# A change to a kernel

A Trainium2 kernel in raw Bass. Each change is traced through the code before it is run; then its result is given, and at the end why.

## The inputs

From the reference program:

~~~python
D_MODEL = 1024
BATCH = 1
SEQ = 256
DEPTH = 2
D_FF = 2816
NORM_EPS = 1e-6
NSA_HEADS = 8
NSA_KV_HEADS = 2
NSA_GROUP = NSA_HEADS // NSA_KV_HEADS
NSA_HEAD_DIM = 64
CMP_BLOCK = 32
CMP_STRIDE = 16
SEL_BLOCK = 64
SEL_TOPK = 16
WINDOW = 512
Q_BLOCK = 128
ROPE_THETA = 10000.0
FORCE_SCORE = 1e4
SSD_HEADS = 16
SSD_HEAD_DIM = 64
SSD_D_INNER = SSD_HEADS * SSD_HEAD_DIM
SSD_GROUPS = 2
SSD_STATE = 128
SSD_CONV = 4
SSD_CHUNK = 128
SSD_NORM_EPS = 1e-5
RWKV_HEAD_DIM = 64
RWKV_HEADS = D_MODEL // RWKV_HEAD_DIM
DECAY_LORA = 64
AAA_LORA = 64
GATE_LORA = 160
RWKV_GN_EPS = 64e-5
N_EVEN = (DEPTH + 1) // 2
N_ODD = DEPTH // 2
NSA_Q_W = NSA_HEADS * NSA_HEAD_DIM
NSA_KV_W = NSA_KV_HEADS * NSA_HEAD_DIM
SSD_XBC = SSD_D_INNER + 2 * SSD_GROUPS * SSD_STATE
IN_SPLITS = (NSA_Q_W, NSA_KV_W, NSA_KV_W, NSA_KV_W, NSA_KV_W, NSA_KV_W, NSA_KV_W,
             NSA_HEADS * 3, SSD_D_INNER, SSD_XBC, SSD_HEADS)
IN_WIDTH = sum(IN_SPLITS)
MIX_OUT_WIDTH = NSA_Q_W + SSD_D_INNER
def setup_inputs(seed=0):
    out = dict(first_inputs(seed))
    for name, value in second_inputs(seed + 1).items():
        if name != "x":
            out[name + "_2"] = value
    return out
def setup_inputs(seed=0):
    import zlib
    import numpy as np
    out = dict(_drawn_inputs(seed))
    spreads = {}
    factors = {'a_cmp_pe_k': 8.0,
     'a_cmp_pe_v': 8.0,
     'c_w1': 8.0,
     'c_w2': 8.0,
     'c_ln_b': 3.984,
     'norm_g_2': 6.185,
     'lam_q2_2': 8.0,
     'subln_g_2': 8.0,
     'final_g_2': 2.672}
    for name, (base, spread) in spreads.items():
        noise = np.random.default_rng([zlib.crc32(name.encode()), seed]).standard_normal(out[name].shape)
        drawn = base * np.exp(spread * noise) if base else spread * noise
        out[name] = __import__('jax').numpy.asarray(drawn.astype(out[name].dtype))
    for name, factor in factors.items():
        out[name] = (out[name] * factor).astype(out[name].dtype)
    return out
~~~

## The kernel

This version passes the check below. Parts that the changes do not touch are left out, as marked.

~~~python
import numpy as np
import concourse.bass as bass
from concourse import mybir
from contextlib import ExitStack
F32 = mybir.dt.float32
ALU = mybir.AluOpType
ACT = mybir.ActivationFunctionType
AX = mybir.AxisListType.X
P = 128
S = 256
T = S // P
D = 1024
KD = D // P
# ... lines 14 to 24 left out
SH = 16
# ... lines 26 to 39 left out
def constants():
# ... lines 41 to 62 left out
    tok = i[:, None, None] + P * np.arange(T)[None, :, None]
# ... lines 64 to 83 left out
        at = self.top if start is None else start
# ... lines 85 to 87 left out
def plan_weights(d):
    plan, at = [], {}
# ... lines 90 to 94 left out
        at[key] = len(plan)
# ... lines 96 to 100 left out
    for layer in range(2):
        ffn(("ffn", 2 * layer), d["ffn1_w_gate"][layer], d["ffn1_w_up"][layer], d["ffn1_w_down"][layer])
        if layer == 0:
# ... lines 104 to 113 left out
            plan.append([(P, (0, 256), (KD, 24), wk[:, :, GL0:GL0 + 24]), (P, (24, 256), (KD, 16), wk[:, :, DT0:DT0 + 16])])
            plan.append([((64 * i, 64 * i + 64), 0, (32, 64), d[n][0].rearrange("(l d) e -> d l e", d=64))
                         for i, n in enumerate(("a_cmp_w1_k", "a_cmp_w1_v"))])
            for c in range(6):
                plan.append([wide(w, XBC0 + 256 * c)])
            for c in range(4):
                plan.append([wide(w, Z0 + 256 * c)])
            at["mixer_out"] = len(plan)
            for c in range(6):
                plan.append([tall(d["ab_w_out"][0], 2 * c)])
        else:
            at["rwkv"] = len(plan)
            square = lambda n: [[wide(d[n][0], 256 * c)] for c in range(4)]
            k_part, r_part = square("c_w_k"), square("c_w_r")
            plan += k_part[:3]
            plan.append([(P, 0, (KD, 64), d["c_w1"][0].rearrange("(k p) n -> p k n", p=P)),
                         (P, 512, (KD, 64), d["c_a1"][0].rearrange("(k p) n -> p k n", p=P))])
            plan.append([(64, 0, (1, D), d["c_w2"][0].rearrange("p (o n) -> p o n", o=1)),
                         ((64, P), 0, (1, D), d["c_a2"][0].rearrange("p (o n) -> p o n", o=1))])
            plan.append(k_part[3])
# ... lines 134 to 141 stand in the diff
        ffn(("ffn", 2 * layer + 1), d["ffn2_w_gate"][layer], d["ffn2_w_up"][layer], d["ffn2_w_down"][layer])
    for layer in range(2):
        at[("hybrid", layer)] = len(plan)
        for c in (0, 2, 4, 1, None, 3, 5, 8, 10, 12, 9, 11, 13, 6, 7, 14, 15):
            plan.append([wide(d["w_in_2"][layer], 4096, 8) if c is None else wide(d["w_in_2"][layer], 256 * c)])
        at[("hybrid_out", layer)] = len(plan)
        for c in range(4):
            plan.append([tall(d["w_out_2"][layer], 2 * c)])
    return plan, at
def model_kernel(nc, d, out, stop=None):
    ctx = ExitStack()
    with ctx:
        def sb(name, shape):
# ... lines 155 to 158 left out
        x = sb("x", [P, T, D])
        xm = sb("xm", [META, D])
        hT = sb("hT", [P, KD, L2])
        gains = sb("gains", [P, 12, D])
# ... lines 163 to 165 left out
        small = sb("small", [P, 512])
        arena = sb("arena", [P, 18656])
        more = sb("more", [P, 2048])
        ps = ctx.enter_context(nc.psum_tensor("ps", [P, 8, 512], F32))
        def const(name, rows=P):
            o, n = CONST[name]
            return cst[0:rows, o:o + n]
        ident, ones = const("ident"), const("ones")
# ... lines 174 to 184 left out
        slot_used = sem("slot_used")
        stage_done = sem("stage_done")
        to_dve, dve_out = sem("to_dve"), sem("dve_out")
        to_act, act_out = sem("to_act"), sem("act_out")
# ... lines 189 to 194 left out
        plan, at = plan_weights(d)
# ... lines 196 to 203 left out
        def step_end(eng, turn):
            eng.drain().then_inc(stage_done, 1)
# ... lines 206 to 218 left out
        def group(o, pairs, frees=0):
            for i, (l, r) in enumerate(pairs):
                last = nc.tensor.matmul(o, l, r, start=(i == 0), stop=(i == len(pairs) - 1))
                if i == 0 and frees:
                    last.then_inc(slot_used, int(frees))
            return last
        def bank_d(n):
            return ps[:, (n - 1) % 4, :]
        def bank_a(n):
            return ps[:, 4 + (n - 1) % 4, :]
        def slot8(n, w=256):
            return ring[:, n % NSLOT, 0:KD * w].rearrange("p (k n) -> p k n", k=KD)
        def slot2(n):
            return ring[:, n % NSLOT, :].rearrange("p (c n) -> p c n", c=2)
        def take_slot(pe, n):
            pe.wait_ge(slot_in[n % NSLOT], slot_value[n])
        def load_slot(sp, n):
            if n >= NSLOT:
                sp.wait_ge(slot_used, n - NSLOT + 1)
# ... lines 238 to 287 left out
        def x_norm_act(act, t, first=False):
# ... lines 289 to 291 left out
            nc.scalar.activation(x_ss[:, t:t + 1], x_ss[:, t:t + 1], ACT.Sqrt, scale=1.0 / D, bias=eps1).then_inc(x_rooted, 1)
# ... lines 293 to 296 left out
        def meta_norm_act(act, new):
# ... lines 298 to 300 left out
            nc.scalar.activation(m_ss, m_ss, ACT.Sqrt, scale=1.0 / D, bias=eps1[0:META]).then_inc(m_rooted, 1)
# ... lines 302 to 331 left out
        def y_dve(dve, t, post, gain):
            z = xn[:, t, :]
            dve.wait_ge(y_done, dve_y())
            nc.vector.tensor_tensor(z[:, 512:1024], ps[:, 2 * t + 1, :], gains[:, gain, 512:1024], ALU.mult).then_inc(y_z, 1)
            y_bias_dve(dve, t, 0, post)
            nc.vector.tensor_tensor(z[:, 0:512], ps[:, 2 * t, :], gains[:, gain, 0:512], ALU.mult).then_inc(y_z, 1)
# ... lines 338 to 349 left out
        def hybrid_end_act(act, col):
            nc.scalar.preload_act_table(ACT.Sqrt)
            if col is None:
# ... lines 353 to 358 left out
                nc.scalar.activation(x_ss[:, 1:2], y_ss[:, 1:2], ACT.Sqrt, scale=1.0 / D, bias=y_bias[:, 0:1]).then_inc(x_rooted, 1)
# ... lines 360 to 379 left out
        def hybrid_final_dve(dve):
# ... lines 381 to 393 left out
            nc.vector.tensor_scalar(y_bias[:, 0:1], y_ss[:, 0:1], 1.0 / D, 1e-6, ALU.mult, ALU.add).then_inc(y_bias_in, 1)
# ... lines 395 to 397 left out
        def product_pe(pe, s0, nk, lag, lhs, meta=False, ready=lambda k: None, amid=lambda: None, final=False, ahead=0, banks=lambda: None):
            def rows(t, k, halves=(0, 1)):
# ... lines 400 to 411 left out
            for k in range(nk - lag):
# ... lines 413 to 417 left out
                if k % 2 == 1:
                    m.then_inc(slot_used, 1)
            for t in tiles:
# ... lines 421 to 426 left out
                for k in range(nk - lag, nk):
# ... lines 428 to 434 left out
                    if t == T - 1 and k % 2 == 1 and k < nk - 1:
                        m.then_inc(slot_used, 1)
                m.then_inc(y_done, 1)
            pe.drain().then_inc(slot_used, 1)
# ... lines 439 to 461 left out
        def ffn_pe(pe, call, between):
# ... lines 463 to 469 left out
            def direct(t):
                for w in range(2):
                    take_slot(pe, s0 + w)
                    for i in range(2):
                        for k in range(KD):
                            m = nc.tensor.matmul(ps[:, 4 + w, 256 * i + P * t:256 * i + P * (t + 1)], slot8(s0 + w)[:, k, i * P:(i + 1) * P],
                                                 hT[:, k, h_cols(t)], start=(k == 0), stop=(k == KD - 1))
                            if t == 1 and w == 1 and i == 0 and k == 0:
                                m.then_inc(slot_used, 1)
                    if t == 1:
                        m.then_inc(gu_done, 1)
            def raw_first(q):
# ... lines 482 to 485 left out
                for w in range(2):
                    take_slot(pe, n + w)
                    first, m = product(gu_a[:, w, 0], w_part(n + w, 0, 0), h_part(0, 0))
                    if w == 0 and q > 1:
                        first.then_inc(slot_used, 1)
# ... lines 491 to 497 left out
            def mixed_first(q):
                n, u = s0 + 2 * q, 10 * call + q - 1
                gu_a, gu_b = gu_banks(q)
                for i, v in ((1, 0), (2, 1), (3, 2)):
                    pe.wait_ge(h_sums, 4 * call + i)
                    for w in range(2):
# ... lines 504 to 506 left out
                        if q == 1 and i == 1 and w == 0:
                            first.then_inc(slot_used, 1)
# ... lines 509 to 626 left out
        def ffn_dve(dve, call, post_col, gain, meta, b1=6, early=lambda dve, part: None):
# ... lines 628 to 670 left out
            g0, g1 = gains[:, gain, 0:512], gains[:, gain, 512:1024]
# ... lines 672 to 722 left out
        def rows(v):
# ... lines 724 to 879 left out
        def mixer_pe(pe):
# ... lines 881 to 898 left out
            def turn_d():
                n = pe_d()
                if n > 4:
                    pe.wait_ge(dve_out, n - 4)
                return bank_d(n)
# ... lines 904 to 938 left out
            for l in range(32):
                for hs in (slice(0, 64), slice(64, P)):
                    m = nc.tensor.matmul(ps[hs, 6, 0:30], w1[hs, l, :], blk[hs, l, :, :], start=(l == 0), stop=(l == 31),
                                         skip_group_check=True)
# ... lines 943 to 946 left out
            for p in range(STEPS):
# ... lines 948 to 1000 left out
                if 0 <= u < len(UNITS):
# ... lines 1002 to 1008 left out
                    rows, half = slice(32 * j, 32 * j + 32), slice((j % 2) * 64, (j % 2) * 64 + 64)
# ... lines 1010 to 1045 left out
        def x_job_pe(pe, job):
            kind = job[0]
            if kind == "norm":
# ... lines 1049 to 1053 left out
                group(ps[:, 6, 0:S], [(ones, zr[:, 4 * g + i, :]) for i in range(4)]).then_inc(nm_ready, 1)
# ... lines 1055 to 1090 left out
            else:
# ... lines 1092 to 1095 left out
                for hh in range(2):
                    h = 2 * i + hh
                    rows, hs = slice(64 * hh, 64 * hh + 64), slice(64 * h, 64 * h + 64)
                    nc.tensor.matmul(b[rows, 0:P], xd[0][:, hs], seg[:, (2 * q) % 4, h % 4, :], start=True, stop=True, skip_group_check=True)
                    nc.tensor.matmul(b[rows, P:S], xd[1][:, hs], seg[:, (2 * q + 1) % 4, h % 4, :], start=True, stop=False,
                                     skip_group_check=True)
# ... lines 1102 to 1210 left out
        def mixer_dve(dve):
            n0 = dve_u.n
            dve_u.n += len(UNITS)
            def next_d():
                n = dve_d()
                dve.wait_ge(to_dve, n)
                return bank_d(n)
            def rope(raw, tmp, rotated, cos, sin):
                nc.vector.tensor_tensor(tmp, rotated, sin, ALU.mult).then_inc(dve_out, 1)
                dlink(dve, nc.vector.tensor_tensor(raw, raw, cos, ALU.mult))
                dve.wait_ge(dve_out, dve_d.n)
# ... lines 1222 to 1307 left out
            for p in range(STEPS):
# ... lines 1309 to 1331 left out
                if p == 1:
                    nc.vector.tensor_copy(kcmp, next_d()[:, 0:30]).then_inc(dve_out, 1)
                    nc.vector.tensor_copy(vcmp[:, :, :], next_d()[:, 0:P].rearrange("p (g n) -> p g n", g=2)).then_inc(dve_out, 1)
# ... lines 1335 to 1339 left out
                if p == 2:
                    dve.wait_ge(m_zero, 2)
                    madd = const("cmpadd").rearrange("p (t o n) -> p t o n", t=T, o=1).broadcast_to([P, T, 4, NCMP])
                    for g in range(2):
                        m = nc.vector.tensor_tensor(pcmp[:, :, 4 * g:4 * g + 4, 0:NCMP],
                                                    next_d()[:, 0:8 * NCMP].rearrange("p (t h n) -> p t h n", t=T, h=4), madd, ALU.add)
                        m.then_inc(dve_out, 1)
                    dve.wait_ge(dve_out, dve_d.n)
# ... lines 1348 to 1365 left out
                if 0 <= u < len(UNITS):
                    t, j = UNITS[u]
                    n, half = n0 + u + 1, slice((j % 2) * 64, (j % 2) * 64 + 64)
                    dve.wait_ge(o_ready, n)
                    nc.vector.tensor_copy(mA[half].rearrange("p (g k) n -> p g k n", g=2)[:, :, j // 2, t * P:(t + 1) * P],
                                          ps[half, 6, 0:2 * P].rearrange("p (g n) -> p g n", g=2)).then_inc(o_taken, 1)
# ... lines 1372 to 1401 left out
            pool.wait_ge(m_zero, 2)
            nc.gpsimd.memset(cid[:, :, :].rearrange("p h n -> p (h n)"), 0.0).then_inc(m_zero, 1)
        def wide8(o):
            return arena[:, o:o + 2048].rearrange("p (k n) -> p k n", k=KD)
        def grow(i):
            return gains[:, i:i + 2, :].rearrange("p a (k n) -> p (a k) n", n=S)
        def bytok(a):
            return a.rearrange("p k n -> p (k n)").rearrange("p (t n) -> p t n", t=T)
        def flat(a):
            return a.rearrange("p k n -> p (k n)")
        wa = [wide8(2048 * i) for i in range(9)]
        w_xx, w_r, w_k, w_ep, w_a, w_rk = wa[0], wa[3], wa[4], wa[6], wa[7], wa[8]
        w_kk, w_c, w_em = grow(0), grow(2), grow(10)
# ... lines 1415 to 1428 stand in the diff
        hflat = hT[:, :, :].rearrange("p k n -> p (k n)")[:, 0:2048]
        at64 = hflat.rearrange("p (h n) -> p h n", h=32)
        at0 = more[0:32, 1024:2048].rearrange("p (h n) -> p h n", h=32)
        m32 = more[:, 1024:2048].rearrange("p (h n) -> p h n", h=32)
        t64 = flat(w_em).rearrange("p (h n) -> p h n", h=32)
        m64 = flat(w_c).rearrange("p (h n) -> p h n", h=32)
        tts = [flat(wa[1 + t]).rearrange("p (h n) -> p h n", h=SH) for t in range(T)]
        ry = hflat.rearrange("p (t n) -> p t n", t=T)
        btk, ktk = arena[:, 12288:13312], arena[:, 13312:14336]
        s0bd = gains[:, 10, :].rearrange("p (j n) -> p j n", j=KD)
        gA = [(arena[:, 768 * b:768 * (b + 1)] if b < 2 else gains[:, 2:4, :].rearrange("p a n -> p (a n)")[:, 768 * (b - 2):768 * (b - 1)])
              .rearrange("p (h w n) -> p h w n", h=2, w=3) for b in range(4)]
        rhs_sb = [arena[:, 1536 + P * b:1536 + P * (b + 1)] for b in range(4)]
        u_sb = [gains[:, 3, 512 + P * b:512 + P * (b + 1)] for b in range(4)]
        yadd = [gains[:, 11, :], more[:, 0:1024]]
        yT = wa[4]
        bonus = small[:, 384:416].rearrange("p (t h) -> p t h", t=T)
        mid = small[:, 416:432].rearrange("p (k t) -> p k t", t=T)
        emid, eend = small[:, 432:440], small[:, 440:448]
# ... lines 1448 to 1458 left out
        job = {}
        def rwkv_pe(pe):
            s = at["rwkv"]
            def turn_a(*name):
                n = pe_a()
                if n > 4:
                    pe.wait_ge(act_out, n - 4)
                job[name] = n
                return n
            def turn_d(*name):
                n = pe_d()
                if n > 4:
                    pe.wait_ge(dve_out, n - 4)
                job[name] = n
                return n
            def norm_product(j):
                pe.wait_ge(act_out, job["k", j])
                n = turn_d("ss", j)
                group(bank_d(n)[:, 0:S], [(const("blockones"), w_c[:, j, :])]).then_inc(to_dve, 1)
            def pair_scores(p2):
                pe.wait_ge(ax_ready, 2 * p2 + 2)
                o = [bank_a(turn_a("x", p2, 0)), bank_d(turn_d("x", p2, 1)) if p2 == 3 else bank_a(turn_a("x", p2, 1))]
                for t in range(T):
                    tk = slice(t * P, (t + 1) * P)
                    for i in range(2):
                        for hh in range(2):
# ... lines 1485 to 1487 left out
                            if t == 1 and i == 1:
                                m.then_inc(to_dve if p2 == 3 and hh == 1 else to_act, 1)
# ... lines 1490 to 1493 left out
            for t in range(T):
                for c in range(KD):
                    pe.wait_ge(mix_ready, KD * t + c + 1)
                    for j in range(4):
                        m = nc.tensor.matmul(bank_a(first[j])[:, t * P:(t + 1) * P], slot8(s + j // 2)[:, c, (j % 2) * P:(j % 2 + 1) * P],
                                             (mix_0[:, c, :], MB[0][:, c, P:S])[t], start=(c == 0), stop=(c == KD - 1))
                        if t == 1 and c == KD - 1:
                            m.then_inc(to_act, 1)
# ... lines 1502 to 1504 left out
            def tile_product(name, j, slot, m_in, frees):
# ... lines 1506 to 1508 left out
                group(bank_a(n)[:, 0:S], [(slot8(slot)[:, c, (j % 2) * P:(j % 2 + 1) * P], m_in[:, c, :]) for c in range(KD)], frees)\
                    .then_inc(to_act, 1)
            def rate_product(j):
                n = [turn_a("sig", j, 0), turn_a("sig", j, 1)]
                for i in range(2):
                    nc.tensor.matmul(bank_a(n[i])[:, 0:S], ring[64 * i:64 * i + 64, S_W2 % NSLOT, j * P:(j + 1) * P],
                                     low[64 * i:64 * i + 64, :], start=True, stop=True).then_inc(to_act, 1)
# ... lines 1516 to 1523 left out
            for c in range(KD):
                for i in range(2):
# ... lines 1526 to 1528 left out
                    if c == 0 and i == 0:
                        m.then_inc(slot_used, 1)
            m.then_inc(to_act, 1)
# ... lines 1532 to 1534 left out
            pe.wait_ge(act_out, job["low",])
# ... lines 1536 to 1540 left out
            tile_product("k", 7, S_K3, MB[0], 0)
# ... lines 1542 to 1547 left out
            pe.wait_ge(mix_ready, 6 * KD)
            for j in range(4):
                r_product(j)
            pair_scores(0)
            r_product(4)
            pair_scores(1)
            r_product(5)
            pair_scores(2)
            r_product(6)
            pair_scores(3)
            r_product(7)
            take_slot(pe, S_G)
            pe.wait_ge(mix_ready, 7 * KD)
# ... lines 1561 to 1567 stand in the diff
                n = turn_a("v", c4)
                for t in range(T):
                    m = group(bank_a(n)[:, t * 256:(t + 1) * 256],
                              [(MB[4][:, c, t * P:(t + 1) * P], slot8(S_V + c4)[:, c, :]) for c in range(KD)], 1 - t)
                m.then_inc(to_act, 1)
            s = S_V + 4
            pe.wait_ge(sc_dve, 1)
            for t in range(T):
                n = turn_d("m32", t)
                for h in range(SH):
                    ch = SH * t + h
                    for g in range(2):
                        m = nc.tensor.matmul(bank_d(n)[64 * g + 32:64 * g + 64, 32 * h:32 * h + 32],
                                             at0[:, ch, :] if g == 0 else at64[64:96, ch, 32:64], t64[64 * g:64 * g + 32, ch, 0:32],
                                             start=True, stop=True, skip_group_check=True)
# ... lines 1583 to 1605 stand in the diff
                pe.wait_ge(dve_out, job["m32", t])
                n = turn_d("t32", t)
                for h in range(SH):
                    ch = SH * t + h
                    for g in range(2):
# ... lines 1611 to 1646 stand in the diff
                for j4 in range(2):
                    n = turn_a("yt", t, j4)
                    for j in range(4):
                        k = 4 * j4 + j
                        if k % 2 == 0:
                            pe.wait_ge(y_gn, 4 * t + k // 2 + 1)
                        m = nc.tensor.transpose(bank_a(n)[:, j * P:(j + 1) * P], ry[:, t, k * P:(k + 1) * P], ident)
                    m.then_inc(to_act, 1)
                if t == 0:
                    pe.wait_ge(dve_out, pe_d.n)
                for k in range(KD):
                    if k % 4 == 0:
                        pe.wait_ge(act_out, job["yt", t, k // 4])
# ... lines 1660 to 1663 left out
                    for h in range(2):
                        m = nc.tensor.matmul(ps[:, 2 * t + h, :], yT[:, k, t * P:(t + 1) * P], slot2(s + k // 2)[:, k % 2, h * 512:(h + 1) * 512],
# ... lines 1666 to 1668 left out
                    elif t == 1 and k % 2 == 1:
                        m.then_inc(slot_used, 1)
            pe.drain().then_inc(slot_used, 1)
        def chunk_pe(pe, t, turn_a, turn_d):
            tk = slice(t * P, (t + 1) * P)
            for i in range(KD + 3):
                if i < KD:
                    j = i
                    n = [turn_d("g", t, j, 0), turn_d("g", t, j, 1)]
                    for w, (l, r) in enumerate(((w_k, w_r), (w_k, w_kk), (w_a, w_r))):
                        for hh in range(2):
# ... lines 1680 to 1682 left out
                            if w == 2:
                                m.then_inc(to_dve, 1)
                if 1 <= i <= KD:
                    j = i - 1
                    pe.wait_ge(dve_out, job["g", t, j, 1])
                    n = turn_a("rhs", t, j)
                    if t == 1:
                        pe.wait_ge(dve_out, job["s", j])
                        nc.tensor.matmul(bank_a(n)[:, 0:P], w_kk[:, j, tk], s0bd[:, j, :], start=True, stop=False, skip_group_check=True)
                    for hh in range(2):
                        m = nc.tensor.matmul(bank_a(n)[:, hh * 64:hh * 64 + 64], gA[j % 4][:, hh, 1, :],
                                             vtk[:, t, j * P + hh * 64:j * P + hh * 64 + 64], start=(t == 0), stop=True,
                                             skip_group_check=True)
                    m.then_inc(to_act, 1)
                if 2 <= i <= KD + 1:
                    j = i - 2
                    pe.wait_ge(act_out, job["rhs", t, j])
# ... lines 1700 to 1702 left out
                    m.then_inc(to_act, 1)
                if i >= 3:
                    j = i - 3
                    pe.wait_ge(act_out, job["u", t, j])
# ... lines 1707 to 1715 left out
                    m.then_inc(to_act, 1)
                    if t == 0:
                        n = turn_d("s", j)
                        group(bank_d(n)[:, 0:P], [(btk[:, j * P:(j + 1) * P], u_sb[j % 4]),
                                                  (ktk[:, j * P:(j + 1) * P], vtk[:, 0, j * P:(j + 1) * P])]).then_inc(to_dve, 1)
        def score_parts(bank, p2, hh):
            b = bank.rearrange("p (t i n) -> p t i n", t=T, i=2)
            hd = slice(4 * p2 + hh, 4 * p2 + hh + 3, 2)
            rows = [slice(32 * q, 32 * q + 32) for q in range(4)]
# ... lines 1725 to 1728 left out
        def rwkv_act(act):
            def next_a():
                n = act_a()
                act.wait_ge(to_act, n)
                return bank_a(n)
            def scores_out(p2):
                for hh in range(1 if p2 == 3 else 2):
# ... lines 1736 to 1741 left out
                    nc.scalar.activation(*corner, ACT.Copy).then_inc(act_out, 1)
            def key_root(j):
                act.wait_ge(dve_out, job["ss", j])
# ... lines 1745 to 1747 left out
            def k_out(j):
# ... lines 1749 to 1751 left out
                nc.scalar.activation(w_c[:, j, :], b, ACT.Square, scale=colB[:, 64 + j:65 + j]).then_inc(act_out, 1)
            def rate_out(j):
                nc.scalar.activation(w_ep[:, j, :], next_a()[:, 0:S], ACT.Sigmoid, bias=colB[:, 48 + j:49 + j]).then_inc(act_out, 1)
                alink(act, nc.scalar.activation(w_a[:, j, :], next_a()[:, 0:S], ACT.Sigmoid, bias=colB[:, 56 + j:57 + j]))
                nc.scalar.activation(MB[2][:, j, :], w_a[:, j, :], ACT.Identity, scale=colB[:, 72 + j:73 + j],
                                     bias=kfix[:, j:j + 1]).then_inc(act_out, 1)
            def r_out(j):
                nc.scalar.activation(w_r[:, j, :], next_a()[:, 0:S], ACT.Copy).then_inc(act_out, 1)
# ... lines 1760 to 1770 left out
            nc.scalar.activation(low[0:64, :], b[0:64, 0:S], ACT.Tanh).then_inc(act_out, 1)
# ... lines 1772 to 1797 left out
            key_root(6)
            decays(5)
            r_out(4)
            key_root(7)
            scores_out(1)
            decays(6)
            r_out(5)
            decays(7)
            scores_out(2)
            r_out(6)
            scores_out(3)
            r_out(7)
            alink(act, nc.scalar.activation(emid, mid[:, :, 1], ACT.Exp, scale=-DECAY))
# ... lines 1811 to 1817 stand in the diff
            act.wait_ge(solved, 1)
            act.wait_ge(tt_zero, 2)
            for b in range(4):
                rows = slice(32 * b, 32 * b + 32)
                m = nc.scalar.activation(tts[1][rows, :, rows], ttx[rows, :, SH:2 * SH].rearrange("p t h -> p h t"), ACT.Copy)
            m.then_inc(sc_act, 1)
            for t in range(T):
                for h in range(2):
                    nc.scalar.activation(gtk[:, t, h * 512:(h + 1) * 512], next_a(), ACT.Copy).then_inc(act_out, 1)
            for w in range(2):
                for j4 in range(2):
                    nc.scalar.activation((btk, ktk)[w][:, j4 * 512:(j4 + 1) * 512], next_a(), ACT.Copy).then_inc(act_out, 1)
            nc.scalar.preload_act_table_set(LN_EXP)
            for t in range(T):
                for i in range(KD + 3):
                    if 1 <= i <= KD:
                        nc.scalar.activation(rhs_sb[(i - 1) % 4], next_a()[:, 0:P], ACT.Copy).then_inc(act_out, 1)
                    if 2 <= i <= KD + 1:
                        nc.scalar.activation(u_sb[(i - 2) % 4], next_a()[:, 0:P], ACT.Copy).then_inc(act_out, 1)
                    if i >= 3:
                        nc.scalar.activation(ry[:, t, (i - 3) * P:(i - 2) * P], next_a()[:, 0:P], ACT.Copy).then_inc(act_out, 1)
# ... lines 1839 to 1847 left out
        def yt_out(act, t, j4):
            n = act_a()
            act.wait_ge(to_act, n)
            nc.scalar.activation(yT[:, 4 * j4:4 * j4 + 4, t * P:(t + 1) * P], bank_a(n).rearrange("p (k n) -> p k n", k=4), ACT.Copy)\
                .then_inc(act_out, 1)
# ... lines 1853 to 1878 left out
        def rwkv_dve(dve):
            col = lambda o, k: colB[:, o + k:o + k + 1]
            def next_d():
                n = dve_d()
                dve.wait_ge(to_dve, n)
                return bank_d(n)
# ... lines 1885 to 1904 left out
            def key_sum(j):
                nc.vector.tensor_scalar(w_c[:, j, :], next_d()[:, 0:S], 1e-24, None, ALU.max).then_inc(dve_out, 1)
            def rate_sum(j):
                dve.wait_ge(act_out, job["sig", j, 1])
# ... lines 1909 to 1917 left out
            dve.wait_ge(to_act, job["low",])
# ... lines 1919 to 1926 left out
            dve.wait_ge(to_act, job["k", 7])
# ... lines 1928 to 1939 left out
            for i in range(KD + 1):
                if i < KD:
                    j = i
                    unit_key(j)
                    nc.vector.tensor_tensor(w_k[:, j, :], MB[2][:, j, :], w_k[:, j, :], ALU.mult).then_inc(kp_ready, 1)
# ... lines 1945 to 1964 left out
            nc.vector.tensor_copy(*corner).then_inc(dve_out, 1)
# ... lines 1966 to 1969 left out
            for b, c in ((0, 0), (2, 0), (1, 32)):
                rows = slice(32 * b, 32 * b + 32)
                m = nc.vector.tensor_copy(t64[rows, :, c:c + 32], tx[rows, :, :].rearrange("p s h -> p h s"))
                if b == 2:
                    m.then_inc(sc_dve, 1)
            for t in range(T):
                b = next_d().rearrange("p (h n) -> p h n", h=SH)
                cs = slice(SH * t, SH * t + SH)
                nc.vector.tensor_copy(m32[32:64, cs, :], b[32:64])
                nc.vector.tensor_copy(m32[96:P, cs, :], b[96:P]).then_inc(dve_out, 1)
            dve.wait_ge(tt_zero, 3)
            for b in range(4):
# ... lines 1982 to 2002 stand in the diff
            nc.vector.tensor_tensor(emid, emid, eend, ALU.mult).then_inc(bonus_in, 1)
            mask3 = cst[:, CONST["upper"][0]:CONST["upper"][0] + 3 * P].rearrange("p (w n) -> p w n", w=3)
            nc.vector.memset(s0bd, 0.0)
            for t in range(T):
                for i in range(KD + 3):
                    if i < KD:
                        for hh in range(2):
                            b = next_d()
                            if i >= 4 or t == 1:
                                dve.wait_ge(to_act, job["y", t if i >= 4 else 0, (i - 4) % KD])
                            nc.vector.tensor_tensor(gA[i % 4][:, hh, :, :], b[:, 0:3 * P].rearrange("p (w n) -> p w n", w=3),
                                                    mask3, ALU.mult).then_inc(dve_out, 1)
                    if i >= 3 and t == 0:
                        j = i - 3
                        b = next_d()
                        for hh in range(2):
                            hs = slice(hh * 64, hh * 64 + 64)
                            m = nc.vector.tensor_scalar(s0bd[hs, j, hs], b[hs, hs], emid[hs, j:j + 1], None, ALU.mult)
                        m.then_inc(dve_out, 1)
# ... lines 2022 to 2035 left out
        def group_stats(dve, t, q):
            y = by_head(ry[:, t, 256 * q:256 * q + 256])
            mean, var, sq = gnm[:, t, 4 * q:4 * q + 4], gnv[:, t, 4 * q:4 * q + 4], by_head(ysq[q])
            dve.wait_ge(act_out, job["y", t, 2 * q + 1])
# ... lines 2040 to 2052 left out
        def rwkv_pool(pool):
            pool.wait_ge(mix_ready, KD + 1)
            nc.gpsimd.memset(more[:, 0:1024], 0.0).then_inc(pool_step, 1)
            pool.wait_ge(pool_step, 1)
            nc.gpsimd.memset(more[:, 0:1024:33], 1.0).then_inc(t_zero, 1)
            for j in range(KD):
                pool.wait_ge(kp_ready, j + 1)
                pool.wait_ge(e_done, 2 * j + 2)
                nc.gpsimd.tensor_tensor(w_k[:, j, :], w_k[:, j, :], w_em[:, j, :], ALU.mult).then_inc(krr, 1)
                pool.wait_ge(act_out, job["r", j])
                nc.gpsimd.tensor_tensor(w_r[:, j, :], w_r[:, j, :], w_c[:, j, :], ALU.mult).then_inc(krr, 1)
                pool.wait_ge(krr, 3 * j + 2)
                nc.gpsimd.tensor_tensor(w_rk[:, j, :], w_k[:, j, :], w_r[:, j, :], ALU.mult).then_inc(krr, 1)
            pool.wait_ge(ax_ready, KD)
            nc.gpsimd.memset(t64[0:32, :, 32:64], 0.0).then_inc(tt_zero, 1)
            pool.wait_ge(to_act, job["g1",])
            nc.gpsimd.memset(flat(wa[2]), 0.0).then_inc(tt_zero, 1)
            pool.wait_ge(to_act, job["v", 3])
            nc.gpsimd.memset(flat(wa[1]), 0.0).then_inc(tt_zero, 1)
            pool.wait_ge(bonus_in, 1)
            for t in range(T):
                pool.wait_ge(act_out, job["g2", t, 1])
                if t == 0:
                    pool.wait_ge(to_dve, job["t64", 1, 1])
# ... lines 2077 to 2081 left out
                nc.gpsimd.tensor_tensor(z, z, gains[:, LN_B, :], ALU.add).then_inc(pool_step, 1)
# ... lines 2083 to 2085 left out
                nc.gpsimd.tensor_tensor(gtk[:, t, :], gtk[:, t, :], gains[:, LN_G, :], ALU.mult).then_inc(yadd_ready, 1)
# ... lines 2087 to 2146 left out
        def hybrid_pe(pe, layer):
# ... lines 2148 to 2177 left out
            for p in range(4, len(FT)):
# ... lines 2179 to 2186 left out
                if p == len(FT) - 1:
                    pe.drain().then_inc(slot_used, 1)
                if p == 7:
                    take_slot(pe, s)
                    x_turn()
                    group(ps[0:8, 7, 0:L2], [(slot8(s, 8)[:, k, :], hT[:, k, :]) for k in range(KD)], frees=True).then_inc(x_ready, 1)
# ... lines 2193 to 2246 left out
                if p - 1 in norms:
# ... lines 2248 to 2250 left out
                    group(f_bank(layer, n)[:, lo:L2], [(ones, hsq[:, h % 2, lo:])]).then_inc(f_ready, 1)
# ... lines 2252 to 2527 left out
~~~

## The check

Each version is built for the chip and then run in the instruction-level simulator with its race detector on. The run must end, and the outputs must be finite and agree with the reference within bounds. A version can fail by a data race, a semaphore race, a deadlock, NaN or inf, wrong values, a read of memory that it has not written, or a refusal by the build. The simulator fills memory that was never written with NaN and refuses most reads of bytes that still belong to an earlier tile.

## Change 1, to the kernel above

~~~diff
--- before.py
+++ after.py
@@ -134,8 +134,8 @@
             plan += r_part
             plan.append([(P, 0, (KD, 160), d["c_g1"][0].rearrange("(k p) n -> p k n", p=P))])
             plan += square("c_w_v")
-            plan.append([(P, 0, (1, D), d["c_g2"][0][0:P, :].rearrange("p (o n) -> p o n", o=1)),
-                         (32, D, (1, D), d["c_g2"][0][P:160, :].rearrange("p (o n) -> p o n", o=1))])
+            plan.append([(P, 0, (1, D), d["c_g2"][0][0:P, :].rearrange("p (o n) -> p o n", o=1))] +
+                        [((32 * r, 32 * r + 32), D, (1, D), d["c_g2"][0][P:160, :].rearrange("p (o n) -> p o n", o=1)) for r in range(4)])
             at["rwkv_out"] = len(plan)
             for c in range(4):
                 plan.append([tall(d["c_w_o"][0], 2 * c)])
@@ -1415,14 +1415,14 @@
         vtk, gtk = bytok(wa[5]), bytok(wa[8])
         MU = [2, 1, 4, 0, 3, 5]
         MB = [wa[1], wa[2], wa[8], wa[5], wa[1], wa[2]]
-        low, sg1, sg2 = more[:, 1024:1280], gains[:, 9, 768:1024], gains[0:32, 9, 512:768]
+        low, sg1, sg2 = more[:, 1024:1280], gains[:, 9, 768:1024], gains[:, 9, 512:640]
         xdiag = arena[:, 0:1024].rearrange("p (t h) -> p t h", t=32)
         amat = arena[:, 1024:2048].rearrange("p (i j) -> p i j", i=32)
         tinv = more[:, 0:1024].rearrange("p (i j) -> p i j", i=32)
         prod = small[:, 128:384]
         csum = prod.rearrange("p (t n) -> p t n", t=T)
         rsel = hT[:, :, :].rearrange("p k n -> p (k n)")[:, 2048:2176]
-        bsum = more[64:80, 1024:1280]
+        bsum = small[:, 128:192]
         kfix = small[:, 480:488]
         ttx = arena[:, 0:1024].rearrange("p (t h) -> p t h", t=32)
         tx = arena[:, 1024:2048].rearrange("p (s h) -> p s h", s=32)
@@ -1561,7 +1561,11 @@
             g1 = ring[:, S_G % NSLOT, 0:KD * 160].rearrange("p (k n) -> p k n", k=KD)
             n = turn_a("g1")
             group(bank_a(n)[:, 0:S], [(g1[:, c, 0:P], MB[5][:, c, :]) for c in range(KD)], 1)
-            group(bank_a(n)[0:32, S:2 * S], [(g1[:, c, P:160], MB[5][:, c, :]) for c in range(KD)]).then_inc(to_act, 1)
+            for c in range(KD):
+                for r in range(4):
+                    m = nc.tensor.matmul(bank_a(n)[32 * r:32 * r + 32, S:S + P], g1[:, c, P:160], MB[5][:, c, (r // 2) * P:(r // 2 + 1) * P],
+                                         start=(c == 0), stop=(c == KD - 1), skip_group_check=True)
+            m.then_inc(to_act, 1)
             pe.wait_ge(mix_ready, 8 * KD)
             for c4 in range(4):
                 take_slot(pe, S_V + c4)
@@ -1583,23 +1587,50 @@
                 m.then_inc(to_dve, 1)
             pe.wait_ge(krr, 3 * KD)
             n = turn_d("bonus", 0)
-            group(bank_d(n)[64:80, 0:S], [(rsel[:, 16 * k:16 * k + 16], w_rk[:, k, :]) for k in range(KD)], 1).then_inc(to_dve, 1)
-            def g2_product(t, h):
-                n = turn_a("g2", t, h)
-                pe.wait_ge(act_out, job["g1",])
-                group(bank_a(n), [(sg1[:, t * P:(t + 1) * P], slot2(s)[:, 0, h * 512:(h + 1) * 512]),
-                                  (sg2[:, t * P:(t + 1) * P], slot2(s)[0:32, 1, h * 512:(h + 1) * 512])]).then_inc(to_act, 1)
+            for k in range(KD):
+                for g in range(4):
+                    m = nc.tensor.matmul(bank_d(n)[32 * g:32 * g + 16, 0:64], rsel[:, 16 * k:16 * k + 16], w_rk[:, k, 64 * g:64 * g + 64],
+                                         start=(k == 0), stop=(k == KD - 1), skip_group_check=True)
+                    if k == 0 and g == 0:
+                        m.then_inc(slot_used, 1)
+            m.then_inc(to_dve, 1)
             def bonus_rows():
                 pe.wait_ge(dve_out, job["bonus", 0])
                 n = turn_d("bonus", 1)
-                for t in range(T):
-                    m = nc.tensor.transpose(bank_d(n)[:, 16 * t:16 * t + 16], bsum[:, t * P:(t + 1) * P], ident[64:80, 64:80])
+                for g in range(4):
+                    rows = slice(32 * g, 32 * g + 16)
+                    m = nc.tensor.matmul(bank_d(n)[64 * (g % 2):64 * (g % 2) + 64, 16 * (g // 2):16 * (g // 2) + 16], bsum[rows, :],
+                                         ident[rows, rows], start=True, stop=True, skip_group_check=True)
                 m.then_inc(to_dve, 1)
+            def token_rows(w, j4):
+                n = turn_a("tok", w, j4)
+                for j in range(4):
+                    m = nc.tensor.transpose(bank_a(n)[:, j * P:(j + 1) * P], (w_a, w_k)[w][:, 4 * j4 + j, 0:P], ident)
+                m.then_inc(to_act, 1)
+            def m64_turn(q):
+                pe.wait_ge(dve_out, job["t32", q // 2])
+                return turn_d("m64", q // 2, q % 2)
+            def t64_turn(q):
+                pe.wait_ge(dve_out, job["m64", q // 2, q % 2])
+                return turn_d("t64", q // 2, q % 2)
+            def m64_product(n, q, i):
+                ch = 8 * q + i
+                return nc.tensor.matmul(bank_d(n)[64:P, 64 * i:64 * i + 64], at64[0:64, ch, :], t64[0:64, ch, :],
+                                        start=True, stop=True, skip_group_check=True)
+            def t64_product(n, q, i):
+                ch = 8 * q + i
+                return nc.tensor.matmul(bank_d(n)[0:64, 64 * i:64 * i + 64], m64[64:P, ch, :], tts[ch // SH][64:P, ch % SH, 64:P],
+                                        start=True, stop=True, skip_group_check=True)
             take_slot(pe, s)
-            g2_product(0, 0)
-            g2_product(0, 1)
-            g2_product(1, 0)
-            g2_product(1, 1)
+            pe.wait_ge(act_out, job["g1",])
+            quads = [(t, h) for t in range(T) for h in range(2)]
+            for t, h in quads:
+                nc.tensor.matmul(bank_a(turn_a("g2", t, h)), sg1[:, t * P:(t + 1) * P], slot2(s)[:, 0, h * 512:(h + 1) * 512],
+                                 start=True, stop=False)
+            for r, (t, h) in enumerate(quads):
+                rows = slice(32 * r, 32 * r + 32)
+                nc.tensor.matmul(bank_a(job["g2", t, h]), sg2[rows, :], slot2(s)[rows, 1, h * 512:(h + 1) * 512],
+                                 start=False, stop=True).then_inc(to_act, 1)
             pe.wait_ge(sc_dve, 2)
             pe.wait_ge(sc_act, 1)
             for t in range(T):
@@ -1611,36 +1642,34 @@
                         lo, hi = slice(64 * g, 64 * g + 32), slice(64 * g + 32, 64 * g + 64)
                         m = nc.tensor.matmul(bank_d(n)[lo, 32 * h:32 * h + 32], m32[hi, ch, :], tts[t][hi, h, hi],
                                              start=True, stop=True, skip_group_check=True)
+                        if ch == 0 and g == 0:
+                            m.then_inc(slot_used, 1)
                     m = nc.tensor.matmul(bank_d(n)[32:64, 32 * h:32 * h + 32], tts[t][32:64, h, 32:64], m32[32:64, ch, :],
                                          start=True, stop=True, skip_group_check=True)
                 m.then_inc(to_dve, 1)
-            for t in range(T):
-                pe.wait_ge(dve_out, job["t32", t])
-                for h8 in range(2):
-                    n = turn_d("m64", t, h8)
-                    for i in range(8):
-                        ch = SH * t + 8 * h8 + i
-                        m = nc.tensor.matmul(bank_d(n)[64:P, 64 * i:64 * i + 64], at64[0:64, ch, :], t64[0:64, ch, :],
-                                             start=True, stop=True, skip_group_check=True)
-                    m.then_inc(to_dve, 1)
-            for t in range(T):
-                for h8 in range(2):
-                    pe.wait_ge(dve_out, job["m64", t, h8])
-                    n = turn_d("t64", t, h8)
-                    for i in range(8):
-                        h = 8 * h8 + i
-                        m = nc.tensor.matmul(bank_d(n)[0:64, 64 * i:64 * i + 64], m64[64:P, SH * t + h, :], tts[t][64:P, h, 64:P],
-                                             start=True, stop=True, skip_group_check=True)
-                    m.then_inc(to_dve, 1)
+            token_rows(0, 0)
+            token_rows(0, 1)
+            for q in range(2):
+                n = m64_turn(q)
+                for i in range(8):
+                    m = m64_product(n, q, i)
+                m.then_inc(to_dve, 1)
+            for q in range(2):
+                n_m, n_t = m64_turn(q + 2), t64_turn(q)
+                for i in range(8):
+                    m = m64_product(n_m, q + 2, i)
+                    if i == 7:
+                        m.then_inc(to_dve, 1)
+                    m = t64_product(n_t, q, i)
+                m.then_inc(to_dve, 1)
+                token_rows(1, q)
+            for q in range(2, 4):
+                n = t64_turn(q)
+                for i in range(8):
+                    m = t64_product(n, q, i)
+                m.then_inc(to_dve, 1)
             bonus_rows()
-            pe.drain().then_inc(slot_used, 1)
             s += 1
-            for w in range(2):
-                for j4 in range(2):
-                    n = turn_a("tok", w, j4)
-                    for j in range(4):
-                        m = nc.tensor.transpose(bank_a(n)[:, j * P:(j + 1) * P], (w_a, w_k)[w][:, 4 * j4 + j, 0:P], ident)
-                    m.then_inc(to_act, 1)
             for t in range(T):
                 chunk_pe(pe, t, turn_a, turn_d)
             for t in range(T):
@@ -1811,7 +1840,7 @@
             nc.scalar.activation(eend, w_c[:, :, P - 1], ACT.Copy).then_inc(emid_done, 1)
             b = next_a()
             nc.scalar.activation(sg1, b[:, 0:S], ACT.Sigmoid)
-            nc.scalar.activation(sg2, b[0:32, S:2 * S], ACT.Sigmoid).then_inc(act_out, 1)
+            nc.scalar.activation(sg2, b[:, S:S + P], ACT.Sigmoid).then_inc(act_out, 1)
             for c in range(4):
                 m = nc.scalar.activation(vtk[:, :, c * 256:(c + 1) * 256], next_a().rearrange("p (t n) -> p t n", t=T), ACT.Copy)
                 m.then_inc(act_out, 1)
@@ -1982,21 +2011,26 @@
                 rows = slice(32 * b, 32 * b + 32)
                 m = nc.vector.tensor_copy(tts[0][rows, :, rows], ttx[rows, :, 0:SH].rearrange("p t h -> p h t"))
             m.then_inc(sc_dve, 1)
-            nc.vector.tensor_copy(bsum, next_d()[64:80, 0:S]).then_inc(dve_out, 1)
+            nc.vector.tensor_copy(bsum, next_d()[:, 0:64]).then_inc(dve_out, 1)
             for t in range(T):
                 b = next_d().rearrange("p (h n) -> p h n", h=SH)
                 cs = slice(SH * t, SH * t + SH)
                 nc.vector.tensor_copy(tts[t][0:32, :, 32:64], b[0:32])
                 nc.vector.tensor_copy(t64[32:64, cs, 0:32], b[32:64])
                 nc.vector.tensor_copy(tts[t][64:96, :, 96:P], b[64:96]).then_inc(dve_out, 1)
-            for t in range(T):
-                for h8 in range(2):
-                    b = next_d().rearrange("p (h n) -> p h n", h=8)
-                    nc.vector.tensor_copy(m64[64:P, SH * t + 8 * h8:SH * t + 8 * h8 + 8, :], b[64:P]).then_inc(dve_out, 1)
-            for t in range(T):
-                for h8 in range(2):
-                    b = next_d().rearrange("p (h n) -> p h n", h=8)
-                    nc.vector.tensor_copy(tts[t][0:64, 8 * h8:8 * h8 + 8, 64:P], b[0:64]).then_inc(dve_out, 1)
+            def m64_out(q):
+                b = next_d().rearrange("p (h n) -> p h n", h=8)
+                nc.vector.tensor_copy(m64[64:P, 8 * q:8 * q + 8, :], b[64:P]).then_inc(dve_out, 1)
+            def t64_out(q):
+                b = next_d().rearrange("p (h n) -> p h n", h=8)
+                nc.vector.tensor_copy(tts[q // 2][0:64, 8 * (q % 2):8 * (q % 2) + 8, 64:P], b[0:64]).then_inc(dve_out, 1)
+            m64_out(0)
+            m64_out(1)
+            for q in range(2):
+                m64_out(q + 2)
+                t64_out(q)
+            t64_out(2)
+            t64_out(3)
             nc.vector.tensor_copy(bonus, next_d()[:, 0:32].rearrange("p (t h) -> p t h", t=T)).then_inc(dve_out, 1)
             dve.wait_ge(dve_out, dve_d.n)
             dve.wait_ge(emid_done, 1)
~~~

### Trace

1. The hunks, in order.
- Plan: the `c_g2[P:160]` rows are now loaded four times, to ring partitions 32r:32r+32 at column D. The slot takes five DMAs instead of two.
- Names: `sg2` becomes `gains[:, 9, 512:640]` and `bsum` becomes `small[:, 128:192]`, both on 128 partitions.
- g1 tail: 8×4 matmuls into `bank_a(n)[32r:32r+32, 256:384]`.
- Bonus 0: 8×4 matmuls into `bank_d(n)[32g:32g+16, 0:64]`. `bonus_rows` becomes four matmuls. The g2 products open four banks at once.
- t32: the first matmul gains a `slot_used` increment. m64 and t64 are interleaved, the `tok` transposes move earlier, and `pe.drain().then_inc(slot_used, 1)` is removed.
- ACT: the `sg2` sigmoid reads `b[:, S:S + P]`.
- DVE: the `bsum` copy reads `[:, 0:64]`, and the m64 and t64 copies are reordered.

2. Slot load. The `(lo, hi)` partition form is already used for `c_a2`. The lines that form `slot_value` and issue the DMAs are left out.

3. g1 tail. Can `start` at c=0 spoil another group? The Trainium skill, "PSUM — Partial Sum Buffer", says a first matmul clears bits, not data, over the bank on the quadrants it writes. r=0 clears partitions 0:32 and r=3 clears 96:128, so each group owns its quadrant. The first group in columns 0:256 has finished all eight terms and keeps its data. All four groups contract over rows 0:128 and differ only in column tile. Quadrant r holds token half r//2 (0,0,1,1). ACT reads 128×128 written values, after `to_act` on the last matmul.

4. g2. `quads` is (0,0),(0,1),(1,0),(1,1), so r//2 = t, and `sg2[rows, :]` holds the tokens of tile t against the copy of the weights on the same partitions. With g1 = a, the v jobs are a+1..a+4 and g2 is a+5..a+8, four distinct banks. The turns wait for `act_out` ≥ a+1..a+4, the v copies, which need nothing later from PE. The four 32-row matmuls use four row tiles and four different banks. `pe.wait_ge(act_out, job["g1",])` covers `sg1` and `sg2`. Whether partitions 32:128 of `gains[:, 9, 512:640]` have another tenant lies in lines left out.

5. `slot_used`. One increment is removed (the drain) and one added (t32, ch=0, g=0). Bonus 0 still gives one, on its first matmul. The total is unchanged. Is the g2 slot released too early? The Trainium skill, "TensorE: Matmul & The Clock Gate", states that matmuls start and end in program order. The t32 matmul follows the last g2 matmul, the slot's last reader, so the release is ordered.

6. Bonus 0. Group g writes partitions 32g:32g+16 for tokens 64g:64g+64, one quadrant each, with full 128-row contraction. `tensor_copy(bsum, next_d()[:, 0:64])` also reads partitions 16:32, 48:64, 80:96 and 112:128, which these matmuls leave alone. Is that unwritten memory? `ps` is one tensor. The `ss` products write `bank_d(n)[:, 0:S]` on all partitions over eight turns, and those rows keep finite older values. `bonus_rows` reads only `rows` = 32g:32g+16, so the stale rows go nowhere. `bsum` overlaps `prod`/`csum`, whose users are left out. The copy comes after `to_dve` for bonus 0, which PE raises after `pe.wait_ge(sc_dve, 1)`.

7. Turn numbers on the DVE side, with bonus 0 = b.
- t32 takes b+1 and b+2, and m64 q=0,1 take b+3 and b+4.
- m64 q=2 takes b+5, t64 q=0 b+6, m64 q=3 b+7, t64 q=1 b+8.
- t64 q=2,3 take b+9 and b+10, and bonus 1 takes b+11.

DVE runs `m64_out(0)`, `m64_out(1)`, `m64_out(2)`, `t64_out(0)`, `m64_out(3)`, `t64_out(1)`, `t64_out(2)`, `t64_out(3)`, which is the same order. In the interleaved loop the m64 increment at i=7 precedes the t64 increment, on separate instructions. For q=0 PE waits for `dve_out` ≥ b+2, b+1, b+3, b+2, all for jobs already issued. For q=1 the largest wait is b+4, and for t64 q=3 it is b+7. No wait asks for an unissued job. The interleaved pair uses rows 0:64 and rows 64:128, but banks b+5 and b+6 are adjacent turns and therefore distinct. `t64_out` writes partitions 0:64 of `tts` while PE reads 64:128. `m64_out(2)` writes ch 16:24 while PE reads ch 0:8.

8. Moved `tok` transposes. The order (0,0),(0,1),(1,0),(1,1) matches ACT's loop. `token_rows(0, 0)` is a+9 and waits for `act_out` ≥ a+5, the first `gtk` copy, which ACT runs after `sc_act`. PE has already waited on that. `w_k` is final at `krr` ≥ 24, and `w_a` was ready for `pair_scores` at `ax_ready`. `btk`/`ktk` lie on `wa[6]`, which is `w_ep`; its readers are left out. The pool wait `to_dve` ≥ b+10 still follows every read of `t64`.

9. `bonus_rows`, values. g=0 goes to partitions 0:64, columns 0:16, and g=1 to 64:128, columns 0:16. g=2 goes to 0:64, columns 16:32, and g=3 to 64:128, columns 16:32. Token 64g+i lands at partition 64(g%2)+i of tile g//2, as `bonus` expects. Nothing accumulates, so the repeated `start=True` is harmless.

10. `bonus_rows`, banks. The operands `bsum[rows, :]` and `ident[rows, rows]` start at partitions 0, 32, 64 and 96, so these are four row tiles of one tiling mode, all writing `bank_d(b+11)`. Do two of them share a quadrant?
- g=0 (row tile 0) and g=2 (row tile 64) both write quadrants 0 and 1.
- g=1 (row tile 32) and g=3 (row tile 96) both write quadrants 2 and 3.

The Trainium skill, "PSUM — Partial Sum Buffer", says two TensorE writes from different row tiles of one tiling mode into one bank and quadrant raise the collision error at four or more columns, and that software must synchronize them. Each matmul here writes 16 columns. Ordered start and end does not keep them apart, since different row tiles overlap in flight. The loop has no wait and no drain, and only the last matmul increments. The replaced transposes both used rows 64:80, a single row tile. The m32 and t32 loops give each row tile its own quadrants, so this sharing is new.

11. Weighing. Counts, turn orders and index maps agree, so no deadlock or wrong value follows from the printed lines. The stale rows of step 6 are finite and unused. The one open fault is in step 10: g=0 against g=2 and g=1 against g=3, unordered writes to one bank and quadrant on every schedule. The forecast is that the run stops at `bonus_rows` with a PSUM bank conflict.

Verdict before the run: it fails with a data race (chance of passing: 27 in 100).

### Result

The version failed with a data race.

~~~text
PsumBankConflict: PSUM bank conflict (core 0): PE WRITE(ps) and the earlier PE WRITE(ps) both use PSUM bank 1, partitions 0-31, and nothing orders them: the earlier instruction is PE instruction #3517 and engine PE is only synchronized with PE instructions through #3495. PSUM collision: two Tensor Engine matmuls from different row tiles (stationary operands at SBUF partitions 0 and 64, tiling mode 32x64) write the same PSUM bank quadrant (partitions 0-63 and 0-63) without ordering. The PE array runs different row tiles of one tiling mode concurrently; on trn2 this is NRT error 1004 (PSUM_COLLISION) at 4 or more fp32 columns per matmul and silently wrong sums at 1-2 columns.
Prior Instruction I-4663 :  PE Matmult wait:S[dve_out]>=30 out=[dt.float32@ps_set+512:[[4096, 64], [1, 16]]] in=[dt.float32@cst_set:[[1906, 16], [1, 16]], dt.float32@small_set+128:[[512, 16], [1, 64]]] start_tensor_calc=True stop_tensor_calc=True tile_size=(32, 64) tile_position=(0, 0) 
Current Instruction I-4665 :  PE Matmult out=[dt.float32@ps_set+528:[[4096, 64], [1, 16]]] in=[dt.float32@cst_set+122048:[[1906, 16], [1, 16]], dt.float32@small_set+32896:[[512, 16], [1, 64]]] start_tensor_calc=True stop_tensor_calc=True tile_size=(32, 64) tile_position=(64, 0) 
~~~

## Trying a fix

Step 10 found it: instructions I-4663 and I-4665 are g=0 and g=2 of `bonus_rows`, row tiles 0 and 64, both on bank 1, partitions 0-63. A repair needs one row tile; contracting all 128 partitions against `ident[:, rows]` gives it without another turn.

~~~diff
--- before.py
+++ after.py
@@ -1600,6 +1600,6 @@
                 for g in range(4):
                     rows = slice(32 * g, 32 * g + 16)
-                    m = nc.tensor.matmul(bank_d(n)[64 * (g % 2):64 * (g % 2) + 64, 16 * (g // 2):16 * (g // 2) + 16], bsum[rows, :],
-                                         ident[rows, rows], start=True, stop=True, skip_group_check=True)
+                    m = nc.tensor.matmul(bank_d(n)[64 * (g % 2):64 * (g % 2) + 64, 16 * (g // 2):16 * (g // 2) + 16], bsum,
+                                         ident[:, rows], start=True, stop=True, skip_group_check=True)
                 m.then_inc(to_dve, 1)
             def token_rows(w, j4):
~~~

All four matmuls now contract rows 0:128, so no two row tiles meet in a quadrant, and the one-hot columns pick the same values. Turn and semaphore counts stay. The new risk is that the stale rows of `bsum` are multiplied by zero: they must be finite, which the earlier full-height `ss` products make likely. A hidden race around the moved `tok` copies into `btk` or the second tenant of `small` remains possible, but passing is more likely. Chance of passing: 82 in 100.

The patched version passed the check.

The run confirms that the conflict is gone and that outputs stay finite and within bounds; the patched version was not run on a chip. The patch cures the fault and gives up no part of the change. The try's sentence "A repair needs one row tile" is too strict: separate banks for the two members of each pair, or a wait between them, would also have removed the conflict. It gives up one protection: stale rows of `bsum` now enter the product times zero, so they must be finite. The forecast's doubts about `btk` and `small` were guesses at left-out lines. No other printed place needs mending.

## Why change 1 failed

The rule that decides the case comes from the Trainium skill, "PSUM — Partial Sum Buffer": different row tiles of one tiling mode writing one bank and quadrant need software ordering, even at different addresses. The collision error was measured from four fp32 columns per matmul, and silently wrong sums at one or two. Each matmul writes 16 columns, so a chip would be harmed too (not run). Before the change, both transposes read `bsum` on partitions 64:80, one row tile, and needed no wait.

The trace in hindsight. The forecast was right, and by the real cause. Step 10 decided it.

Four steps rested partly on left-out lines:
- Step 2, for `slot_value`.
- Steps 4 and 8, for other tenants of `gains[:, 9, 512:640]` and readers of `w_ep`.
- Step 6, for the users of `prod`/`csum`.

Step 8's statement on `w_a` and `ax_ready` was a guess, since the `pair_scores` matmuls are not printed. The patched version keeps all the printed lines that these doubts concern, so they are settled for the simulator only.

The trace's second pair, g=1 against g=3, shares one row tile in the patched version as well.

To carry over. When a change splits a product into matmuls whose operands start at different 32-partition offsets, list the row tile, PSUM bank and output quadrants of each. Two different row tiles of one tiling mode on one bank and quadrant need separate banks or quadrants, a wait or an explicit drain between them, or a common row tile, even when their columns are disjoint.
